# A change to a kernel

A Trainium2 kernel in Tile. Each change is traced through the code before it is run; then its result is given, and at the end why.

## The inputs

From the reference program:

~~~python
D_MODEL = 1024
BATCH = 1
SEQ = 512
DEPTH = 1
HEAD_DIM = 64
FOX_HEADS = 8
FOX_WIDTH = FOX_HEADS * HEAD_DIM
DIFF_HEADS = 4
DIFF_QK_WIDTH = DIFF_HEADS * 2 * HEAD_DIM
DIFF_V_DIM = 2 * HEAD_DIM
DIFF_V_WIDTH = DIFF_HEADS * DIFF_V_DIM
IN_WIDTH = 3 * FOX_WIDTH + FOX_HEADS + 2 * DIFF_QK_WIDTH + DIFF_V_WIDTH + 2 * D_MODEL
MEM_LEN = 256
CROSS_HEADS = 4
CROSS_WIDTH = CROSS_HEADS * HEAD_DIM
N_GROUPS = 4
EXPERTS_PER_GROUP = 8
N_EXPERTS = N_GROUPS * EXPERTS_PER_GROUP
TOP_K = 2
D_FF_EXPERT = 512
MOE_BLOCK = 256
Q_BLOCK = 128
ROPE_THETA = 10000.0
NORM_EPS = 1e-6
SUBLN_EPS = 1e-5
FGATE_BIAS_INIT = 3.0
kernel_name = 'hybrid_fox_diffattn_hmoe_block'
~~~

The reference program's inputs, by name, type and shape:

~~~text
x: float32 [1, 512, 1024]
mem: float32 [1, 256, 1024]
positions: int32 [1, 512]
g_mix: float32 [1, 1024]
w_in: float32 [1, 1024, 5128]
b_fgate: float32 [1, 8]
w_branch_a: float32 [1, 512, 1024]
w_branch_b: float32 [1, 512, 1024]
w_out: float32 [1, 1024, 1024]
lambda_q1: float32 [1, 64]
lambda_k1: float32 [1, 64]
lambda_q2: float32 [1, 64]
lambda_k2: float32 [1, 64]
g_diff_sub: float32 [1, 128]
g_cross: float32 [1, 1024]
g_mem: float32 [1, 1024]
w_cq: float32 [1, 1024, 256]
w_ckv: float32 [1, 1024, 512]
w_co: float32 [1, 256, 1024]
g_ffn: float32 [1, 1024]
w_group: float32 [1, 1024, 4]
b_group: float32 [1, 4]
w_expert: float32 [1, 1024, 32]
b_expert: float32 [1, 32]
w_exp_gate: float32 [1, 32, 1024, 512]
w_exp_up: float32 [1, 32, 1024, 512]
w_exp_down: float32 [1, 32, 512, 1024]
g_final: float32 [1024]
~~~

## The kernel

This version passes the check below. Parts that the changes do not touch are left out, as marked.

~~~python
import math
from contextlib import ExitStack
from fractions import Fraction
import concourse.bass as bass
import concourse.tile as tile
from concourse import mybir
from concourse.bass import ds
from concourse._compat import with_exitstack
F32 = mybir.dt.float32
F32R = mybir.dt.float32r
BF = mybir.dt.bfloat16
I32 = mybir.dt.int32
AF = mybir.ActivationFunctionType
OP = mybir.AluOpType
AX = mybir.AxisListType
P = 128
D = 1024
S = 512
NT = S // P
KD = D // P
MEM = 256
NE = 32
CAP = 64
QUAD = 4
NEG = -1.0e30
NPG = 18
NLD = 3
NPG2 = 4
RING = 15
EARLY = {10: "Z", 11: "Y"}
FF = 512
LAM0 = 0.8 - 0.6 * math.exp(-0.0)
@with_exitstack
# ... lines 34 to 40 stand in the diff
    cp = ctx.enter_context(tc.tile_pool(name="cp", bufs=1))
    pgp = ctx.enter_context(tc.tile_pool(name="pgp", bufs=NPG))
    ps = ctx.enter_context(tc.tile_pool(name="ps", bufs=1, space=bass.MemoryType.PSUM))
    ctx.enter_context(tc.manual_schedule())
    wstack, cstack = ExitStack(), ExitStack()
    c2 = cstack.enter_context(tc.tile_pool(name="c2", bufs=1, side="right"))
    c1 = wstack.enter_context(tc.tile_pool(name="c1", bufs=1))
    wk = wstack.enter_context(tc.tile_pool(name="wk", bufs=2))
    def page(shape, dt, name):
        return pgp.tile(list(shape), dt, name=name, tag="pg")
    bufs = {"w": 7, "pt": 5, "xn": 3, "tiny": 32, "ld": NLD}
    def work(shape, dt, name, tag="w"):
        return wk.tile(list(shape), dt, name=name, tag=tag, bufs=bufs[tag])
    def half(shape, dt, name):
        return work(shape, dt, name, "pt")
    def big(name, shape=(P, D), dt=F32, tag="xn"):
# ... lines 57 to 59 left out
    def bank(name, tag):
        return ps.tile([P, 512], F32, name=name, tag=tag, bufs={"a": 2, "s": 4, "y": 2}[tag])
    def bcast(ap, n):
        return bass.AP(tensor=ap.tensor, offset=ap.offset, ap=[[0, P], [1, n]])
    xv = x[0].rearrange("(t p) d -> p t d", p=P)
    X = [page([P, 2, D], F32, f"x{i}") for i in range(2)]
    def xt(t):
        return X[t // 2][:, t % 2]
    def gvec(src, name, tag="xn"):
        t = big(name, tag=tag)
        nc.sync.dma_start(t, bcast(src, D))
        return t
    gm = c1.tile([P, KD], F32, name="gm")
    nc.scalar.dma_start(gm, small_g)
    sma = c1.tile([P, 409], F32, name="sma")
    gcc, bf, invf, gsub = (sma[:, a:b] for a, b in ((8, 16), (16, 24), (24, 56), (376, 377)))
# ... lines 76 to 83 stand in the diff
    A.preload_act_table_set("natural_log_exp_and_others")
    XT = [page([P, 2, KD, P], F32, f"xT{i}") for i in range(2)]
    def xT(t, k0=0, n=KD):
        return XT[t // 2][:, t % 2, k0:k0 + n]
    def xt_load(t, k0=0, n=KD):
        nc.sync.dma_start(xT(t, k0, n), x_t[t].rearrange("p (k s) -> p k s", k=KD)[:, k0:k0 + n])
    xt_load(0, 0, 4)
    class Stream:
        def __init__(self):
# ... lines 93 to 95 left out
            self.scale, self.new, self.land, self.ahead = {}, {}, {}, {}
        def add(self, src, k, n):
            self.spec.append((src, k, n))
            return len(self.spec) - 1
        def load(self, upto):
            while self.loaded < min(upto, 2 * len(self.spec), self.done + self.ahead.get(self.loaded // 2, NLD)):
                i, j = divmod(self.loaded, 2)
                src, k, n = self.spec[i]
                sl = slice(j * k // 2, (j + 1) * k // 2)
                if i in self.land:
                    if j == 0:
                        self.land[i] = page([P, k, n], F32, f"wr{i}")
                    raw = self.land[i][:, sl]
# ... lines 109 to 111 left out
                nc.sync.dma_start(raw, src[:, sl])
                if i in self.scale:
                    V.tensor_tensor(raw, raw, self.scale[i][:, sl, None].to_broadcast([P, k // 2, n]), op=OP.mult)
                self.loaded += 1
        def split(self, upto):
            while self.done < min(upto, 2 * len(self.spec)):
                i, j = divmod(self.done, 2)
                self.load(self.done + 1)
                _, k, n = self.spec[i]
                if j == 0:
                    self.hl[i] = [self.new.get((i, u), page)([P, k, n], F32R, f"w{u}{i}") for u in "hl"]
                hi, lo = self.hl[i]
                sl = slice(j * k // 2, (j + 1) * k // 2)
                n = k // 2 // 2 if self.done < 2 else k // 2
                for k0 in range(0, k // 2, n):
                    d = slice(sl.start + k0, sl.start + k0 + n)
# ... lines 128 to 138 left out
    def split(hi, lo, src):
        A.activation(hi, src, AF.Copy)
        V.tensor_tensor(lo, src, hi.bitcast(F32), op=OP.subtract)
    W = Stream()
    def wcols(col):
        return W.add(w_inp[(col - 8 * (col > 1536)) // 256].rearrange("p (k n) -> p k n", k=KD), KD, 256)
# ... lines 145 to 157 left out
    c_dv[1] = wcols(2824)
    W.load(1)
    xt_load(0, 4, 4)
    W.load(2)
    for t in range(1, NT):
        xt_load(t)
    W.load(3)
    nc.sync.dma_start(sma, small_a)
# ... lines 166 to 172 stand in the diff
    V.tensor_scalar(identf, jp, 0.0, None, op0=OP.is_equal)
    epsd = cp.tile([P, 1], F32, name="epsd")
    G.memset(epsd, 1e-6)
    onesf = c1.tile([P, P], F32, name="onesf")
    G.memset(onesf, 1.0)
    onesb = c2.tile([P, P], BF, name="onesb")
    G.memset(onesb, 1.0)
    rT = c1.tile([P, NT], F32, name="rT")
    RT = c1.tile([P, S], F32, name="RT")
    def rsqrt(ss, n, inv_n, eps, name):
        v = tiny([P, n], name + "_v")
        G.tensor_scalar(v, ss, inv_n, eps, op0=OP.mult, op1=OP.add)
# ... lines 185 to 198 left out
        V.scalar_tensor_tensor(t, yf, v, yf, op0=OP.mult, op1=OP.mult)
        V.tensor_scalar(t, t, -0.5, 1.5, op0=OP.mult, op1=OP.add)
        y2 = tiny([P, 1], f"{name}_z") if y2 is None else y2
        V.tensor_tensor(y2, yf, t, op=OP.mult)
        return y2
    def rms_stat(src, name, pool=False, out=None):
        junk = work([P, D], BF, name + "_j")
        ss = tiny([P, 1], name + "_ss")
        A.activation(junk, src, AF.Square, accum_out=ss)
        ln = tiny([P, 1], name + "_ln")
        A.activation(ln, ss, AF.Ln, scale=1.0 / D, bias=epsd)
        r0 = tiny([P, 1], name + "_r0")
        A.activation(r0, ln, AF.Exp, scale=-0.5)
        v = tiny([P, 1], name + "_v")
        if not pool:
            V.tensor_scalar(v, ss, 1.0 / D, 1e-6, op0=OP.mult, op1=OP.add)
            return newton(r0, v, name, out)
        G.tensor_scalar(v, ss, 1.0 / D, 1e-6, op0=OP.mult, op1=OP.add)
        t, y = tiny([P, 1], name + "_t"), tiny([P, 1], name + "_z")
        G.tensor_tensor(t, r0, v, op=OP.mult)
        G.tensor_tensor(t, t, r0, op=OP.mult)
        G.tensor_scalar(t, t, -0.5, 1.5, op0=OP.mult, op1=OP.add)
        G.tensor_tensor(y, r0, t, op=OP.mult)
        return y
    def t4(dst, src, n=4):
        for j in range(n):
            PE.transpose(dst[:, j * P:(j + 1) * P], src[:, j * P:(j + 1) * P], identf)
    def mm3(o, lh, ll, rh, rl, first, last):
        PE.matmul(o, lh, rh, start=first, stop=False)
        PE.matmul(o, lh, rl, start=False, stop=False)
        PE.matmul(o, ll, rh, start=False, stop=last)
# ... lines 230 to 232 left out
    HH = [page([P, 4, S], F32R, f"hh{q}") for q in range(2)]
    HL = [page([P, 4, S], F32R, f"hl{q}") for q in range(2)]
    def hk(H, k, sl=slice(0, S)):
        return H[k // 4][:, k % 4, sl]
    fv = page([P, NT, 512], F32, "fv")
    def nat_unit(chunk, t, dst, d0, name, nt=1, tag="a"):
        wh, wl = W.use(chunk, t // 2)
        o = bank(f"{name}p{t}", tag)
        for i in range(nt):
            sl = slice((t + i) * P, (t + i + 1) * P)
            gemm(o[:, 256 * i:256 * i + 256], KD, lambda k: hk(HH, k, sl), lambda k: hk(HL, k, sl),
                 lambda k: wh[:, k, :], lambda k: wl[:, k, :])
        def evac():
            for i in range(nt):
                A.activation(dst[:, t + i, d0:d0 + 256], o[:, 256 * i:256 * i + 256], AF.Copy, scale=rT[:, t + i:t + i + 1])
        return evac
    def t_unit(chunk, j, evac, name):
        wh, wl = W.use(chunk, j)
        o = bank(f"{name}p{j}", "a")
        sl = slice(j * P, (j + 1) * P)
        gemm(o, KD, lambda k: wh[:, k, sl], lambda k: wl[:, k, sl], lambda k: hk(HH, k), lambda k: hk(HL, k))
        return lambda: evac(j, o)
    def h_split(t, qs=(0, 1)):
        sl = slice(t * P, (t + 1) * P)
        for q in qs:
            split(HH[q][:, :, sl], HL[q][:, :, sl], xT(t, 4 * q, 4))
    def h_gain(t, k0=0, n=KD):
        v = xT(t, k0, n)
        V.tensor_tensor(v, v, gm[:, k0:k0 + n, None].to_broadcast([P, n, P]), op=OP.mult)
# ... lines 262 to 264 left out
    for i in range(14):
        PE.matmul(warm[:, 0:P], identf, identf, start=True, stop=True)
# ... lines 267 to 275 left out
    for t in range(NT):
        evs.append(nat_unit(c_fv[0], t, fv, 0, "fv0", tag="as"[t // 2]))
# ... lines 278 to 292 left out
    for k in range(KD):
        PE.matmul(pz[0:16, :], lg[:, k, :], hk(HH, k), start=(k == 0), stop=False)
        PE.matmul(pz[0:16, :], lg[:, k, :], hk(HL, k), start=False, stop=(k == KD - 1))
    pR = bank("pR", "y")
    for t in range(NT):
        PE.matmul(pR[:, t * P:(t + 1) * P], rT[:, t:t + 1].to_broadcast([P, P]), identf, start=True, stop=True)
# ... lines 299 to 301 left out
    zT = work([16, S], F32, "zT")
    V.tensor_tensor(zT, pz[0:16, :], RT[0:16], op=OP.mult)
    fqk = {}
    def fox_unit(c, w, j):
        if c not in fqk:
            fqk[c] = [page([P, 2, 2, S], F32R, f"fqk{c}{u}") for u in "hl"]
        h, l = (t[:, w, j] for t in fqk[c])
        sc = 0.125 if w == 0 else 1.0
        def evac(j, o):
            v = work([P, S], F32, f"fn{w}{c}{j}")
            V.tensor_tensor(v, o, RT, op=OP.mult)
            A.activation(h, v, AF.Copy, scale=sc)
# ... lines 314 to 317 left out
    for t in range(NT):
        PE.transpose(pzt[:, t * 16:t * 16 + 16], zT[:, t * P:(t + 1) * P], identf[0:16, 0:16])
# ... lines 320 to 322 left out
    V.tensor_tensor(zt, zv[:, :, 0:8], bf[:, None, :].to_broadcast([P, NT, 8]), op=OP.add)
# ... lines 324 to 330 left out
    A.activation(lna, ea, AF.Ln, bias=1.0)
    logf = work([P, NT, 8], F32, "logf")
    V.scalar_tensor_tensor(logf, zf, 0.0, lna, op0=OP.min, op1=OP.subtract)
    trif = c1.tile([P, P], F32, name="trif")
    V.tensor_scalar(trif, jp, 0.0, None, op0=OP.is_ge)
    identb = c1.tile([P, P], BF, name="identb")
    V.tensor_scalar(identb, jp, 0.0, None, op0=OP.is_equal)
    maskb = c1.tile([P, P], BF, name="maskb")
    V.tensor_scalar(maskb, jp, 0.0, NEG, op0=OP.is_gt, op1=OP.mult)
    ltb = c2.tile([P, P], BF, name="ltb")
    V.tensor_scalar(ltb, jp, 0.0, None, op0=OP.is_ge)
    cT = big("cT", (64, S), F32R)
    jm = c1.tile([64, 8], F32, name="jm")
    G.iota(jm, pattern=[[-1, 8]], base=0, channel_multiplier=1, allow_small_or_imprecise_dtypes=True)
# ... lines 345 to 348 left out
    V.tensor_tensor(sel8, jm, jm2, op=OP.add)
# ... lines 350 to 352 left out
    for u in range(NT):
        PE.matmul(pc[:, 8 * u:32], onesf if u else trif, logf[:, 0:NT - u].rearrange("p t c -> p (t c)"),
# ... lines 355 to 360 left out
    for t in range(NT):
        PE.transpose(pct[0:8, t * P:(t + 1) * P], cq[:, t, :], identf)
    ev()
    A.activation(cT[0:8], pct[0:8, :], AF.Copy)
# ... lines 365 to 373 left out
    def rotary_angles():
        G.tensor_scalar(gcc, gcc, 0.125, None, op0=OP.mult)
        G.tensor_tensor(wr, wr, gfc[:, :, None].to_broadcast([P, KD, 36]), op=OP.mult)
        rot["sc"] = page([P, 16, P], F32, "rt")
# ... lines 378 to 380 left out
        G.tensor_tensor(ang, pf[:, :, None].to_broadcast([P, NT, 32]), invf[:, None, :].to_broadcast([P, NT, 32]),
# ... lines 382 to 391 left out
        G.tensor_tensor(k, k, kh, op=OP.subtract)
# ... lines 393 to 400 left out
    def rotary_tables():
# ... lines 402 to 404 left out
        G.tensor_tensor(z2, hf, hf, op=OP.mult)
# ... lines 406 to 412 left out
        G.tensor_tensor(sp, sp, hf, op=OP.mult)
        cn = horner([(-1.0) ** i / math.factorial(2 * i) for i in range(8)], scratch(10))
        sn = scratch(7)
        G.tensor_tensor(sn, sp, cn, op=OP.mult)
        G.tensor_scalar(sn, sn, 2.0, None, op0=OP.mult)
        cs = scratch(8)
        G.tensor_tensor(cs, sp, sp, op=OP.mult)
        G.tensor_scalar(cs, cs, -2.0, 1.0, op0=OP.mult, op1=OP.add)
        for i, (src, nm) in enumerate(((cs, "c"), (sn, "s"))):
            d4 = rot["sc"][:, 12 * i:12 * i + 4].rearrange("p t (a b) -> p t a b", b=32)
            G.tensor_copy(d4, src[:, :, None, :].to_broadcast([P, NT, 4, 32]))
            rot["d4" + nm] = d4
    def rotary_spread():
        r = big("rot", (P, 2, S))
# ... lines 427 to 433 left out
    def lam_calc():
        V.tensor_scalar(gs8, gsub, 1.0 - LAM0, None, op0=OP.mult)
        es = []
        for i in range(2):
# ... lines 438 to 442 left out
            es.append(e)
        V.scalar_tensor_tensor(lam, es[0], LAM0, es[1], op0=OP.add, op1=OP.subtract)
    YAH = page([P, 4, S], F32R, "yah")
    YAL = page([P, 4, S], F32R, "yal")
    def qk_mm(banks, rows, d, j, q0, n):
        for u, w in ((0, 0), (0, 1), (1, 0)):
            for o, r0 in zip(banks, rows):
                r = slice(r0, r0 + 64)
                PE.matmul(o[:, 0:n], d[u][r, 0, j, q0:q0 + P], d[w][r, 1, j, 0:n], start=(u + w == 0), stop=False)
    class Fox:
# ... lines 453 to 455 left out
        def prep(self):
            st = Fox.state[self.pr] = {"cb": big(f"cb{self.pr}", (P, 2, S))}
            for i in range(2):
                o = bank(f"cbp{self.pr}{i}", "s")
                h = 2 * self.pr + i
                PE.matmul(o, sel8[:, h:h + 1].to_broadcast([64, P]), cT, start=True, stop=True)
                A.activation(st["cb"][:, i, :], o, AF.Copy)
        def scores(self):
# ... lines 464 to 467 left out
            for i in range(2):
                PE.matmul(self.banks[i][:, b * P:n], identb, maskb, start=False, stop=True)
        def soft(self):
            pr, b, n = self.pr, self.b, self.n
            st = Fox.state[pr]
# ... lines 473 to 483 left out
            for i in range(2):
                A.activation(self.p[i][:, 0:n], self.p[i][:, 0:n], AF.Exp, bias=bi[:, i:i + 1],
                             accum_out=self.ls[:, i:i + 1])
        def combine(self):
            ri = tiny([P, 2], f"ri{self.pr}{self.b}")
            V.reciprocal(ri, self.ls)
            for i in range(2):
                p = self.p[i][:, 0:self.n]
                V.tensor_scalar(p, p, ri[:, i:i + 1], None, op0=OP.mult)
# ... lines 493 to 502 left out
        def av(self):
            pr, b = self.pr, self.b
            st = Fox.state[pr]
# ... lines 506 to 518 left out
    def swap_matrix():
        for i in range(4):
            sl = slice(32 * i, 32 * i + 32)
# ... lines 522 to 543 left out
    class Diff:
# ... lines 545 to 555 left out
        def soft(self):
# ... lines 557 to 561 left out
            for i in range(4):
# ... lines 563 to 565 left out
                A.activation(t[:, 0:n], self.banks[i][:, 0:n], AF.Exp, bias=bi[:, i:i + 1], scale=0.125,
                             accum_out=ls[:, i:i + 1])
                p.append(t)
            self.p, self.ls = p, ls
        def combine(self):
            g, b, n = self.g, self.b, self.n
            ri = tiny([P, 4], f"dr{g}{b}")
            V.reciprocal(ri, self.ls)
            rl = tiny([P, 4], f"dm{g}{b}")
            V.tensor_scalar(rl, ri, lam, None, op0=OP.mult)
            for u in range(2):
                p1, p2 = self.p[2 * u], self.p[2 * u + 1]
                V.tensor_scalar(p2[:, 0:n], p2[:, 0:n], rl[:, 2 * u + 1:2 * u + 2], None, op0=OP.mult)
                V.scalar_tensor_tensor(p1[:, 0:n], p1[:, 0:n], ri[:, 2 * u:2 * u + 1], p2[:, 0:n],
                                       op0=OP.mult, op1=OP.subtract)
# ... lines 581 to 609 left out
        def scale(self):
# ... lines 611 to 633 left out
    def mem_stat():
        ss = tiny([P, 2], "nm_ss")
        for t in range(2):
            junk = work([P, D], BF, f"nm{t}_j")
# ... lines 638 to 642 left out
    def mem_trans(t):
# ... lines 644 to 646 left out
        sl = slice(t * P, (t + 1) * P)
# ... lines 648 to 654 left out
    def kv_unit(i, j):
# ... lines 656 to 660 left out
        sl = slice(j * P, (j + 1) * P)
# ... lines 662 to 694 left out
    def branch_unit(br_, c, j):
# ... lines 696 to 698 left out
        sl = slice(j * P, (j + 1) * P)
        gemm(o, 4, lambda k: wh[:, k, sl], lambda k: wl[:, k, sl], lambda k: YH[:, k, :], lambda k: YL[:, k, :])
        def evac():
# ... lines 702 to 710 left out
            for i in range(2):
                sl = slice(i * S // 2, (i + 1) * S // 2)
# ... lines 713 to 758 left out
    W.scale[c_cq] = gcc
# ... lines 760 to 763 left out
    its = [Fox(pr, b) for pr in range(4) for b in range(NT)] + [Diff(g, b) for g in range(2) for b in range(NT)]
# ... lines 765 to 769 left out
    prev = fin = done = rows = None
    W.lazy = True
    Fox(0, 0).prep()
    for n, it in enumerate(its):
# ... lines 774 to 817 left out
        done, prev, fin = prev, it, fin2
# ... lines 819 to 841 left out
    pg2 = ctx.enter_context(tc.tile_pool(name="pg2", reuse_waits="tile", bufs=NPG2))
    gq = ctx.enter_context(tc.tile_pool(name="gq", reuse_waits="tile", bufs=1))
    wk = wstack.enter_context(tc.tile_pool(name="wk2", reuse_waits="tile", bufs=2))
    bufs = {"w": 1, "tiny": 32, "q": 2, "qt": 1, "y": 2, "hT": 2, "R": NT}
# ... lines 846 to 848 left out
    def out_unit(t, c, *more):
# ... lines 850 to 855 left out
        for u in (t, *more):
            if more:
                out_part(o[u], u, wh, wl, KD - 1)
            xs = xt(u)[:, 256 * c:256 * c + 256]
            V.tensor_tensor(xs, o[u], xs, op=OP.add)
    def out_part(o, t, wh, wl, k):
        sl = slice(t % 2 * P, (t % 2 + 1) * P)
# ... lines 863 to 879 left out
        A.activation(q, o, AF.Copy, scale=CX["nc", t])
# ... lines 881 to 894 left out
    def cross_soft(t):
# ... lines 896 to 899 left out
        for i in range(2):
# ... lines 901 to 903 left out
            for m in range(2):
                A.activation(p[i][:, m, :], b[:, m * MEM:(m + 1) * MEM], AF.Exp, bias=mx[:, 2 * i + m:2 * i + m + 1],
                             accum_out=ls[:, 2 * i + m:2 * i + m + 1])
# ... lines 907 to 932 left out
    def cross_out(t):
        wh, wl = W.hl[c_co]
        y = CX["yT", t]
        for c in range(2):
            o = bank(f"co{t}{c}", "a")
            sl = slice(512 * c, 512 * c + 512)
            gemm(o, 2, lambda k: y[:, 0, k], lambda k: y[:, 1, k], lambda k: wh[:, k, sl], lambda k: wl[:, k, sl])
            xs = xt(t)[:, sl]
            V.tensor_tensor(xs, o, xs, op=OP.add)
    L = cp.tile([P, NT, 36], F32, name="L")
    def ffn_split(t):
        if t % 2 == 0:
            for u in "hl":
                CX[u, t // 2] = page([P, 2, D], F32R, f"hn{u}{t // 2}")
        h, l = CX["h", t // 2][:, t % 2], CX["l", t // 2][:, t % 2]
        r = CX["nf", t]
        A.activation(h, xt(t), AF.Copy, scale=r)
        V.scalar_tensor_tensor(l, xt(t), r, h.bitcast(F32), op0=OP.mult, op1=OP.subtract)
# ... lines 951 to 958 left out
    def router(t):
        hT = CX["hT", t]
        o = bank(f"lg{t}", "yyaa"[t])
        for k in range(KD):
            PE.matmul(o[0:36, 0:P], wr[:, k], hT[:, k], start=(k == 0), stop=(k == KD - 1))
# ... lines 964 to 966 left out
    def router_t(t):
        o = bank(f"lgt{t}", "yyaa"[t])
        PE.transpose(o[:, 0:36], CX["lT", t], identf[0:36, 0:36])
        V.scalar_tensor_tensor(L[:, t], o[:, 0:36], CX["nf", t], br, op0=OP.mult, op1=OP.add)
    def iota(shape, pattern, base, mult, name, pool=cp):
        t = pool.tile(shape, F32, name=name)
        G.iota(t, pattern=pattern, base=base, channel_multiplier=mult, allow_small_or_imprecise_dtypes=True)
        return t
    down4 = iota([P, 4], [[-1, 4]], 8, 0, "down4", c2)
    down32 = iota([P, NE], [[-1, NE]], 64, 0, "down32", c2)
    slot_f = iota([P, CAP], [[1, CAP]], 1, 0, "slot_f")
# ... lines 978 to 980 left out
    G.tensor_tensor(slot_p, slot_p, ge64, op=OP.add)
    identr = cp.tile([NE, NE], BF, name="identr")
    G.tensor_copy(identr, identf[0:NE, 0:NE])
    Mb = c2.tile([P, NT, NE], BF, name="Mb")
    Wh = [cp.tile([P, NT, NE], F32, name=f"Wh{i}") for i in range(2)]
    mm_ = cp.tile([P, NT, 3], F32, name="mm_")
    def route(t):
        R = work([P, 4, NE + 4], F32, f"R{t}", "R")
        el, ec, pn, e2 = (R[:, i, 0:NE] for i in range(4))
        g1, gp = R[:, 0, NE:NE + 4], R[:, 1, NE:NE + 4]
        gi, k0, k1 = (R[:, 2, NE + i:NE + i + 1] for i in range(3))
# ... lines 992 to 998 left out
        def top(k, v):
            return lambda: V.tensor_reduce(k, v, axis=AX.X, op=OP.max)
        def compare(out, v, k, op, by=None):
            return lambda: V.tensor_scalar(out, v, k, by, op0=op, **({} if by is None else {"op1": OP.mult}))
        return [
# ... lines 1004 to 1007 left out
            masked(el, L[:, t, 4:36], gp[:, :, None].to_broadcast([P, 4, 8]), m0),
# ... lines 1009 to 1023 left out
    rk = cp.tile([P, NT, NE], F32, name="rk")
    GQ, XG = {}, {}
    def ranks(t):
        if t == 0:
            CX["pr"] = bank("pr", "y")
        for u in range(t + 1):
            PE.matmul(CX["pr"][:, t * NE:(t + 1) * NE], ltb if u == t else onesb, Mb[:, u], start=(t == 0),
                      stop=(u == t), skip_group_check=True)
        V.tensor_tensor(rk[:, t], CX["pr"][:, t * NE:(t + 1) * NE], Mb[:, t], op=OP.mult)
    def onehot(q, t):
        if t == 0:
            GQ[q] = gq.tile([P, NT, QUAD, CAP], F32R, name="G", tag="G")
        V.tensor_tensor(GQ[q][:, t], rk[:, t, QUAD * q:QUAD * q + QUAD, None].to_broadcast([P, QUAD, CAP]),
                        slot_f[:, None, :].to_broadcast([P, QUAD, CAP]), op=OP.is_equal)
    def gather(q, kb, t, o, first):
        for u in "hl":
            PE.matmul(o, CX[u, t // 2][:, t % 2, kb * P:(kb + 1) * P], GQ[q][:, t].rearrange("p e s -> p (e s)"),
# ... lines 1041 to 1047 left out
    class Experts:
# ... lines 1049 to 1051 left out
        def fetch(self, new, e, i):
            if i < 4:
                t, w = new([P, 2, 2, FF], F32, f"gu{i}"), w_gu
            else:
                t, w, i = new([P, 2, 2, FF], F32, f"dn{i}"), w_dn, i - 4
# ... lines 1057 to 1059 left out
        def load(self, new):
            while self.next in EARLY:
                self.next += 1
            if self.next < 6 * NE:
# ... lines 1064 to 1066 left out
        def one(self, n, new):
            p, r = divmod(n, 12)
            a, i = (r // 4, r % 4) if r < 8 else (r % 2, 4 + (r - 8) // 2)
            if n < 6 * NE - 4:
# ... lines 1071 to 1073 left out
            if n < 6 * NE - 1:
                return
            es = (2 * p, 2 * p + 1)
            for j in range(2):
                for i in (4, 5):
                    for k in (slice(0, 1), slice(1, 2)) if (j, i) == (1, 5) else (slice(0, 2),):
                        for e in es:
                            src = w_dn[e, i - 4].rearrange("p (j k f) -> p j k f", j=2, k=2)
# ... lines 1082 to 1095 left out
    for step in """T0 N0 U20 Q0 U21 K0 T1 N1 U30 U22 W Q1 S0 M0 K1 U23 U31 N2 T2 S1 P0 Q2 M1 U32 A0 U33 K2 T3 O0 N3 S2
        M2 Q3 P1 X0 K3 F0 A1 S3 M3 P2 R0 O1 L0 P3 F1 z0.0 A2 X1 z0.1 z0.2 z0.3 z0.4
        z0.5 A3 z0.6 z0.7 z0.8 O2 z0.9 z0.10 z0.11 E E E E R1 z0.12 z0.13 H0 X2 F2 L1 r0 O3 o0 z1.0 z1.1 H1 z1.2 z1.3
# ... lines 1099 to 1104 left out
        elif f == "E":
            EX.load(page)
# ... lines 1107 to 1115 left out
        else:
            {"N": lambda t: x_stat(t, "nc"), "F": ffn_stat, "r": ranks, "o": lambda t: onehot(0, t), "X": x_trans, "T": cross_trans, "Q": cross_q, "K": cross_qt, "S": cross_scores, "P": cross_ptrans,
             "A": cross_av, "O": cross_out, "H": ffn_split, "R": router,
             "L": router_t}[f](t)
    for n in range(len(EX.pool), RING):
        EX.load(page2 if 10 <= n < 10 + NPG2 else page)
    pr = CX["pr"]
    for u in range(NT):
        PE.matmul(pr[:, NT * NE:NT * NE + NE], onesb, Mb[:, u], start=False, stop=(u == NT - 1),
                  skip_group_check=True)
    whl = cp.tile([P, NT, NE, 2], F32R, name="whl")
    cnti = cp.tile([1, NE + 1], I32, name="cnti")
    wstack.close()
    cstack.close()
    mk = ctx.enter_context(tc.tile_pool(name="mk", reuse_waits="tile", bufs=2))
    def mt(shape, name, dt=F32, bufs=2):
        return mk.tile(list(shape), dt, name=name, tag=name, bufs=bufs)
    for n, tag in EARLY.items():
        EX.pool[n] = lambda shape, dt, name, tag=tag: mt(shape, tag, dt, 1)
        EX.one(n, EX.pool[n])
    def weights():
        ge = mt([P, NT, 4], "ge", bufs=1)
        V.tensor_tensor(ge, L[:, :, 0:4], mm_[:, :, 2:3].to_broadcast([P, NT, 4]), op=OP.subtract)
        A.activation(ge, ge, AF.Exp)
        gw = mt([P, NT], "gw", bufs=1)
        V.tensor_reduce(gw, ge, axis=AX.X, op=OP.add)
        ex = mt([P, NT], "ex", bufs=1)
        V.tensor_tensor(ex, mm_[:, :, 1], mm_[:, :, 0], op=OP.subtract)
        A.activation(ex, ex, AF.Exp)
        V.scalar_tensor_tensor(gw, ex, 1.0, gw, op0=OP.add, op1=OP.mult)
        V.reciprocal(gw, gw)
        V.tensor_tensor(ex, gw, ex, op=OP.mult)
        for o, w in zip(Wh, (gw, ex)):
            V.tensor_tensor(o, o, w[:, :, None].to_broadcast([P, NT, NE]), op=OP.mult)
        V.tensor_tensor(Wh[0], Wh[0], Wh[1], op=OP.add)
        split(whl[:, :, :, 0], whl[:, :, :, 1], Wh[0])
        cnt = mt([1, NE + 1], "cnt", F32, 1)
        V.tensor_copy(cnt[:, 0:NE], pr[0:1, NT * NE:NT * NE + NE])
        V.tensor_reduce(cnt[:, NE:NE + 1], pr[0:1, NT * NE:NT * NE + NE], axis=AX.X, op=OP.max)
        V.tensor_copy(cnti, cnt)
    WS = {}
    mA = mt([P, 5, 256], "A", F32, 1)
    def gather_out(q, kb, o):
        if kb == 0:
            XG[q] = XG[q - 1] if q else page([P, KD, QUAD * CAP], F32, "xg")
        A.activation(XG[q][:, kb], o, AF.Copy, scale=gfc[:, kb:kb + 1])
    def gather_all(q, kb):
        o = bank(f"ga{kb}", "s")[:, 0:QUAD * CAP]
# ... lines 1164 to 1166 left out
    def slot_weights(q):
        o = bank("ws", "s")
        for i in range(2):
            for t in range(NT):
                PE.matmul(o[:, 4 * i:4 * i + 4], GQ[q][:, t, 2 * i:2 * i + 2].rearrange("p e s -> p (e s)"),
                          whl[:, t, QUAD * q + 2 * i:QUAD * q + 2 * i + 2].rearrange("p e u -> p (e u)"),
                          start=(i + t == 0), stop=(t == NT - 1), skip_group_check=True)
        w = mt([P, 2], "ws")
        for a in range(2):
            r = slice(CAP * a, CAP * a + CAP)
            V.tensor_reduce(w[r], o[r, 0:8].rearrange("p (i a u) -> p i a u", a=2, u=2)[:, :, a], axis=AX.X, op=OP.add)
        WS[2 * q], WS[2 * q + 1] = w[:, 0:1], w[:, 1:2]
    def gate_up(gu, xg, w, i):
        for j in range(2):
            for f in range(2):
                PE.matmul(gu[64 * f:64 * f + 64, :], xg(2 * i + j), w[:, :, j, 256 * f:256 * f + 256],
                          start=(i + j == 0), stop=(i + j == 4))
    def silu_mul(gu, th, h):
        A.activation(th, gu[:, 0:256], AF.Tanh, scale=0.5)
# ... lines 1186 to 1188 left out
    def hidden_t(h, hT):
        pt = bank("pth", "s")
        t4(pt, h, 2)
        A.activation(hT.rearrange("p a b s -> p (a b s)"), pt[:, 0:256], AF.Copy, scale=0.5)
# ... lines 1193 to 1195 left out
    def down(hT, w, f, y, js=(0, 1)):
        for j in js:
            for a in range(len(hT)):
                PE.matmul(y[j][64 * a:64 * a + 64, :], hT[a][:, f % 2, f // 2], w(a, f)[:, j, f % 2],
                          start=(f == 0), stop=(f == 3))
    def down_out(y, ws, rows, y2=None, js=(0, 1)):
        y2 = y2 or mt([P, 2, 2, FF], "Y", F32R, 1)
        yh, yl = y2[:, 0], y2[:, 1]
        for j in js:
            A.activation(yh[rows, j], y[j][rows], AF.Copy, scale=ws)
            V.scalar_tensor_tensor(yl[rows, j], y[j][rows], ws, yh[rows, j].bitcast(F32), op0=OP.mult, op1=OP.subtract)
        return yh[rows], yl[rows]
    at = xt
    def combine(y, oh, t):
        banks = [bank(f"cb{j}", "s") for j in range(2)]
        for u in range(2):
            for j in range(2):
                PE.matmul(banks[j], oh[:, t * P:(t + 1) * P], y[u][:, j], start=(u == 0), stop=(u == 1))
        for j in range(2):
            sl = slice(512 * j, 512 * j + 512)
            xs = at(t)[:, sl]
            V.tensor_tensor(xs, banks[j], xs, op=OP.add)
    rkT = mA[0:NE, 3].bitcast(BF)
    def slots_t(p):
        o = bank("oh", "s")
        for a in range(2):
            PE.matmul(o[64 * a:64 * a + 64, :], identr[:, 2 * p + a:2 * p + a + 1].to_broadcast([NE, CAP]), rkT,
                      start=True, stop=True)
        oh = mt([P, S], "ohT", F32R, 1)
        V.tensor_scalar(oh, o, slot_p, None, op0=OP.is_equal)
        return oh
    def ranks_t():
        prt = bank("prt", "y")
        for t in range(NT):
            PE.transpose(prt[0:NE, t * P:(t + 1) * P], rk[:, t], identf)
        A.activation(rkT, prt[0:NE, :], AF.Copy)
    def overflow():
        spare = NPG2 - sum(EX.pool[n] is page2 for n in range(6 * NE - 8, 6 * NE))
        mreg = nc.values_load(cnti[0:1, NE:NE + 1], min_val=0, max_val=S)
        with tc.If(mreg > CAP):
            with tc.For_i(0, NE, 1) as e:
                ce = nc.values_load(cnti[0:1, ds(e, 1)], min_val=0, max_val=S)
                with tc.If(ce > CAP):
                    pages = [EX.fetch(page2 if i < spare else page, e, i) for i in range(6)]
                    sa = page([P, 1024], F32, "sa")
                    so = page([P, 1024], F32R, "oho")
                    oh = so[0:CAP, 256:768]
                    sb = mA[:, 2, 0:16]
                    rke, wse = sb[:, 0:NT], sb[0:CAP, 4:5]
# ... lines 1245 to 1251 stand in the diff
                            V.tensor_tensor(g, rke[:, :, None].to_broadcast([P, NT, CAP]),
                                            slot_f[:, None, :].to_broadcast([P, NT, CAP]), op=OP.is_equal)
                            xg = sa[:, 256:768].rearrange("p (k s) -> p k s", k=KD)
                            for kb in range(KD):
                                o = bank("gao", "s")[:, 0:CAP]
                                for t in range(NT):
                                    for u in "hl":
                                        PE.matmul(o, CX[u, t // 2][:, t % 2, kb * P:(kb + 1) * P], g[:, t],
                                                  start=(t == 0 and u == "h"), stop=(t == NT - 1 and u == "l"))
                                V.tensor_scalar(xg[:, kb], o, gfc[:, kb:kb + 1], None, op0=OP.mult)
                            ow = bank("wso", "s")
                            for t in range(NT):
                                PE.matmul(ow[0:CAP, 0:2], g[:, t], wte[:, t], start=(t == 0), stop=(t == NT - 1))
                            V.tensor_reduce(wse, ow[0:CAP, 0:2], axis=AX.X, op=OP.add)
                            po = bank("poh", "s")
                            for t in range(NT):
                                PE.transpose(po[0:CAP, t * P:(t + 1) * P], g[:, t].bitcast(F32), identf)
                            V.tensor_copy(oh, po[0:CAP, :])
# ... lines 1270 to 1276 left out
                            y = down_out(y, wse, slice(0, CAP))
                            for t in range(NT):
                                combine(y, oh, t)
    xb = {}
    def x_bank(t):
        xb[t] = b = bank(f"xb{t}", "assy"[t])
        PE.matmul(b, identf, at(t)[:, 512:], start=True, stop=False)
    def first_rows(i):
        if i == 0:
            gather0(NT - 1, 0)
        if i == 1:
            ranks_t()
        if i < 3:
            gather0(NT - 1, i + 1)
# ... lines 1291 to 1308 stand in the diff
        more = q + 1 < NE // QUAD
        final = not more and qi == 1
        h = []
        for a in range(2):
            e = 2 * p + a
            sl = slice((2 * qi + a) * CAP, (2 * qi + a + 1) * CAP)
            gu = bank(f"gu{e}", "a")
            for i in range(4):
                if e == 0:
# ... lines 1318 to 1323 stand in the diff
                weights()
            h.append(silu_mul(gu, mA[:, 4 * a], mA[:, 4 * a]))
# ... lines 1326 to 1335 stand in the diff
            for t in range(NT):
                onehot(1, t)
        late = more and qi == 1
        for t in range(NT):
            if late:
                for kb in (2 * t, 2 * t + 1):
                    gather_all(q + 1, kb)
            if final and t < 3:
                x_bank(t)
            elif prev is not None and not final:
                combine(*prev, t)
            if t == 1:
                hT.append(hidden_t(h[1], slot4(mA[:, 2])))
# ... lines 1349 to 1351 left out
        y = [bank(f"yd{j}", "y") for j in range(2)]
        if final:
            break
        for f in range(4):
            down(hT, lambda a, f: EX.pages[2 * p + a, 4 + f // 2], f, y)
            if f % 2 == 1:
                EX.used(12 * p + 8 + f // 2 * 2, 12 * p + 9 + f // 2 * 2)
        prev = (down_out(y, WS[p], slice(0, P)), oh)
# ... lines 1360 to 1366 stand in the diff
            down(hT, lambda a, f: EX.pages[2 * p + a, 4 + f // 2], f, y, (j,))
    def rows(o, t, j, first):
        for u in range(2):
            PE.matmul(o, oh[:, t * P:(t + 1) * P], y2[:, u, j], start=first and u == 0, stop=(u == 1))
    def half_sum(t):
        b = bank(f"cl{t}", "sass"[t])
        rows(b, t, 0, True)
        xs = at(t)[:, 0:512]
        V.tensor_tensor(xs, b, xs, op=OP.add)
# ... lines 1376 to 1413 stand in the diff
    down_half(1, (0, 1))
# ... lines 1415 to 1439 stand in the diff
    1.0, 0.7498942017555237, 0.5623413324356079, 0.4216965138912201,
    0.3162277638912201, 0.23713737726211548, 0.17782793939113617, 0.1333521455526352,
    0.10000000149011612, 0.0749894231557846, 0.05623413249850273, 0.04216964915394783,
    0.03162277489900589, 0.023713737726211548, 0.017782794311642647, 0.013335213996469975,
    0.009999999776482582, 0.007498942315578461, 0.005623413249850273, 0.0042169648222625256,
    0.003162277629598975, 0.0023713738191872835, 0.0017782794311642647, 0.0013335214462131262,
# ... lines 1446 to 1452 stand in the diff
    import numpy as _np
    import concourse.bacc as _bacc
    import concourse.tile as _tile
    from concourse import mybir as _mybir
    from concourse.bass_utils import run_bass_kernel_spmd as _run
    nc = _bacc.Bacc("TRN2", target_bir_lowering=False, num_devices=1, dynamic_dma_scratch_size=1024)
    arrays, args = {}, []
    given = {n: _np.asarray(a) for n, a in inputs.items()}
    given["x_t"] = given["x"][0].reshape(NT, P, KD, P).transpose(0, 3, 2, 1).reshape(NT, P, KD * P)
    w = given["w_in"][0]
    w2 = _np.concatenate([w[:, :1536], w[:, 1544:]], axis=1)
    given["w_inp"] = w2.reshape(KD, P, 20, 256).transpose(2, 1, 0, 3).reshape(20, P, KD * 256)
    def cols(v):
        return v.reshape(-1, P).T
    def rows(v):
        return _np.broadcast_to(v.reshape(1, -1), (P, v.size))
    def tiles(v):
        return v.reshape(KD, P, -1).transpose(1, 0, 2).reshape(P, -1)
    pos = cols(given["positions"].reshape(-1).astype(_np.int32)).copy().view(_np.float32)
    small = [_np.zeros((P, 8), _np.float32), cols(given["g_cross"]), rows(given["b_fgate"]),
             rows(_np.array(_INV_FREQ, dtype=_np.float32))]
    small += [rows(given[n]) for n in ("lambda_q1", "lambda_k1", "lambda_q2", "lambda_k2")]
    small += [tiles(w[:, 1536:1544]), cols(given["g_diff_sub"]), pos, _np.zeros((P, 28), _np.float32)]
    given["small_g"] = cols(given["g_mix"])
# ... lines 1477 to 1483 stand in the diff
    given["w_dn"] = down.reshape(NE, 2, 2, P, 2, FF).transpose(0, 1, 3, 4, 2, 5).reshape(NE, 2, P, 4 * FF)
    for name in _INS:
        a = _np.ascontiguousarray(given[name])
        arrays[f"in_{name}_dram"] = a
        args.append(nc.dram_tensor(f"in_{name}_dram", a.shape, _mybir.dt.from_np(a.dtype), kind="ExternalInput").ap())
    for i, (shape, dtype) in enumerate(_OUTS):
        dt = _mybir.dt.from_np(_np.dtype(dtype))
        args.append(nc.dram_tensor(f"out_{i}_dram", shape, dt, kind="ExternalOutput").ap())
# ... lines 1492 to 1496 left out
~~~

## The check

Each version is built for the chip and then run in the instruction-level simulator with its race detector on. The run must end, and the outputs must be finite and agree with the reference within bounds. A version can fail by a data race, a semaphore race, a deadlock, NaN or inf, wrong values, a read of memory that it has not written, or a refusal by the build. The simulator fills memory that was never written with NaN and refuses most reads of bytes that still belong to an earlier tile. Tile gives a tile its slot at its first write; tiles of one tag take their slots in the order in which the code first writes them, while other ready work may be reordered; a deadlock over slots is found when the kernel is built.

## Change 1, to the kernel above

~~~diff
--- before.py
+++ after.py
@@ -34,7 +34,7 @@
 def tile_hybrid_block(
     ctx: ExitStack,
     tc: tile.TileContext,
-    x, mem, w_branch_a, w_branch_b, w_out, g_mem, w_cq, w_ckv, w_co, x_t, w_inp, small_g, small_a, small_b, small_c, w_gu, w_dn, out,
+    x, mem, w_branch_a, w_branch_b, w_out, g_mem, w_cq, w_ckv, w_co, x_t, w_inp, small_g, small_a, small_b, small_c, g_final, w_gu, w_dn, out,
 ):
     nc = tc.nc
     V, A, PE, G = nc.vector, nc.scalar, nc.tensor, nc.gpsimd
@@ -76,8 +76,7 @@
     lamv = sma[:, 56:312].rearrange("p (i c) -> p i c", c=64)
     lg_r = sma[:, 312:376].rearrange("p (k c) -> p k c", c=8)
     pos_i = sma[:, 377:381].bitcast(I32)
-    smc = cp.tile([P, 2 * KD], F32, name="smc")
-    gfc, gfn = smc[:, 0:KD], smc[:, KD:2 * KD]
+    gfc = cp.tile([P, KD], F32, name="gfc")
     smb = c2.tile([P, KD * 36 + 36], F32, name="smb")
     wr = smb[:, 0:KD * 36].rearrange("p (k c) -> p k c", c=36)
     br = smb[:, KD * 36:]
@@ -166,7 +165,7 @@
     for i in range(2):
         nc.sync.dma_start(X[i], xv[:, 2 * i:2 * i + 2])
     nc.sync.dma_start(smb, small_b)
-    nc.sync.dma_start(smc, small_c)
+    nc.sync.dma_start(gfc, small_c)
     jp = c1.tile([P, P], F32, name="jp")
     G.iota(jp, pattern=[[1, P]], base=0, channel_multiplier=-1, allow_small_or_imprecise_dtypes=True)
     identf = cp.tile([P, P], F32, name="identf")
@@ -1245,7 +1244,7 @@
                     V.tensor_copy(rke, rk[:, :, ds(e, 1)].rearrange("p t o -> p (t o)"))
                     wte = so[:, 768:776].rearrange("p (t u) -> p t u", u=2)
                     V.tensor_copy(wte, whl[:, :, ds(e, 1)].rearrange("p t o u -> p t (o u)"))
-                    for c in range(1, S // CAP):
+                    with tc.For_i(1, S // CAP, 1) as c:
                         with tc.If(ce > c * CAP):
                             V.tensor_scalar(rke, rke, -float(CAP), None, op0=OP.add)
                             g = so[:, 0:256].rearrange("p (t s) -> p t s", t=NT)
@@ -1291,18 +1290,6 @@
         for i in [0, 1] if i == 0 else [i + 1] if i < 3 else []:
             for j in range(2):
                 gather_out(0, 2 * i + j, CX["g0"][i][:, 256 * j:256 * j + 256])
-    gfin = []
-    def gain_rows():
-        dg = page([P, KD, P], F32, "dg")
-        ones = mA[:, 4, 0:P]
-        G.memset(ones, 1.0)
-        V.tensor_tensor(dg, identf[:, None, :].to_broadcast([P, KD, P]), gfn[:, :, None].to_broadcast([P, KD, P]),
-                        op=OP.mult)
-        gfin.append(gq.tile([P, D], F32, name="gfin", tag="G"))
-        for j in range(2):
-            o = bank(f"gf{j}", "s")
-            PE.matmul(o, ones, dg[:, 4 * j:4 * j + 4].rearrange("p a b -> p (a b)"), start=True, stop=True)
-            A.activation(gfin[0][:, 512 * j:512 * j + 512], o, AF.Copy)
     prev = None
     for p in range(NE // 2):
         q, qi = divmod(p, 2)
@@ -1318,6 +1305,8 @@
                     first_rows(i)
                 gate_up(gu, lambda k: XG[q][:, k, sl], EX.pages[e, i], i)
                 EX.used(12 * p + 4 * a + i)
+                if e == NE - 1:
+                    combine(*prev, i)
                 if e == NE - 1 and i == 0:
                     overflow()
             if e == 0:
@@ -1326,10 +1315,9 @@
             if a == 0 and more and qi == 0 and p > 0:
                 for t in range(NT):
                     onehot(q + 1, t)
-            if a == 0 and final:
-                gain_rows()
-                for t in range(NT):
-                    combine(*prev, t)
+            if a == 0 and p == NE // 2 - 2:
+                gfin = gq.tile([P, D], F32, name="gfin", tag="G")
+                nc.sync.dma_start(gfin, bcast(g_final, D))
         hT = [hidden_t(h[0], slot4(mA[:, 1]))]
         if p == 0:
             slot_weights(0)
@@ -1360,7 +1348,7 @@
     A.preload_act_table_set("natural_log_exp_and_others")
     ov = out[0].rearrange("(t p) d -> p t d", p=P)
     junk, junk2 = (page([P, 512], BF, f"junk{i}") for i in range(2))
-    st = mt([P, NT, 8], "st", bufs=1)
+    st = mt([P, 8, NT], "st", bufs=1)
     y2 = mt([P, 2, 2, FF], "Y", F32R, 1)
     def down_half(j, fs=range(4)):
         for f in fs:
@@ -1376,38 +1364,37 @@
     def half_stat(t):
         xs = at(t)[:, 0:512]
         if t < NT // 2:
-            A.activation(junk, xs, AF.Square, accum_out=st[:, t, 0:1])
+            A.activation(junk, xs, AF.Square, accum_out=st[:, 0, t:t + 1])
         else:
-            V.tensor_tensor_reduce(junk2, xs, xs, 1.0, 0.0, OP.mult, OP.add, st[:, t, 0:1])
-        G.tensor_scalar(st[:, t, 2:3], st[:, t, 0:1], 1.0 / D, 1e-6, op0=OP.mult, op1=OP.add)
+            V.tensor_tensor_reduce(junk2, xs, xs, 1.0, 0.0, OP.mult, OP.add, st[:, 0, t:t + 1])
     def half_gain(t):
         xs = at(t)[:, 0:512]
-        G.tensor_tensor(xs, xs, gfin[0][:, 0:512], op=OP.mult)
+        V.tensor_tensor(xs, xs, gfin[:, 0:512], op=OP.mult)
     def last(t):
         if t == NT - 1:
             x_bank(t)
         rows(xb[t], t, 1, False)
-        s1, q, ln, r0 = (st[:, t, i:i + 1] for i in range(1, 5))
-        A.activation(junk, xb[t], AF.Square, accum_out=s1)
-        A.activation(ln, s1, AF.Ln, scale=1.0 / D, bias=q)
+        A.activation(junk, xb[t], AF.Square, accum_out=st[:, 1, t:t + 1])
+    def mean(t):
+        s0, s1, q, v = (st[:, i, t:t + 2] for i in range(4))
+        V.tensor_scalar(q, s0, 1.0 / D, 1e-6, op0=OP.mult, op1=OP.add)
+        V.scalar_tensor_tensor(v, s1, 1.0 / D, q, op0=OP.mult, op1=OP.add)
+    def root(t):
+        v, ln, r0 = (st[:, i, t:t + 2] for i in range(3, 6))
+        A.activation(ln, v, AF.Ln)
         A.activation(r0, ln, AF.Exp, scale=-0.5)
     def factor(t):
-        s1, q, _, r0, v, w, r = (st[:, t, i:i + 1] for i in range(1, 8))
-        E = V if t in (0, NT - 1) else G
-        E.tensor_scalar(v, s1, 1.0 / D, q, op0=OP.mult, op1=OP.add)
-        E.tensor_tensor(w, r0, v, op=OP.mult)
-        E.tensor_tensor(w, w, r0, op=OP.mult)
-        E.tensor_scalar(w, w, -0.5, 1.5, op0=OP.mult, op1=OP.add)
-        E.tensor_tensor(r, r0, w, op=OP.mult)
+        v, _, r0, w, r = (st[:, i, t:t + 2] for i in range(3, 8))
+        V.tensor_tensor(w, r0, v, op=OP.mult)
+        V.tensor_tensor(w, w, r0, op=OP.mult)
+        V.tensor_scalar(w, w, -0.5, 1.5, op0=OP.mult, op1=OP.add)
+        V.tensor_tensor(r, r0, w, op=OP.mult)
     def norm(t):
-        r = st[:, t, 7:8]
+        r = st[:, 7, t:t + 1]
         xo = page([P, D], F32, "xo")
-        if t == 0:
-            V.tensor_scalar(xo[:, 0:512], at(t)[:, 0:512], r, None, op0=OP.mult)
-        else:
-            A.activation(xo[:, 0:512], at(t)[:, 0:512], AF.Copy, scale=r)
-        V.scalar_tensor_tensor(xo[:, 512:], xb[t], r, gfin[0][:, 512:], op0=OP.mult, op1=OP.mult)
-        for sl in (slice(0, 512), slice(512, D)) if t in (0, NT - 1) else (slice(0, D),):
+        A.activation(xo[:, 0:512], at(t)[:, 0:512], AF.Copy, scale=r)
+        V.scalar_tensor_tensor(xo[:, 512:], xb[t], r, gfin[:, 512:], op0=OP.mult, op1=OP.mult)
+        for sl in (slice(0, 512), slice(512, D)):
             nc.sync.dma_start(ov[:, t, sl], xo[:, sl])
     down_half(0)
     down_out(y, WS[p], slice(0, P), y2, (0,))
@@ -1415,25 +1402,28 @@
     for t in range(NT):
         if t == NT // 2:
             down_half(1, (2, 3))
+            half_gain(0)
+            half_gain(1)
             down_out(y, WS[p], slice(0, P), y2, (1,))
         half_sum(t)
         if t < NT // 2:
             half_stat(t)
-            half_gain(t)
     half_stat(2)
     half_stat(3)
+    last(0)
+    last(1)
+    mean(0)
+    last(2)
+    root(0)
     half_gain(2)
-    last(0)
+    last(3)
     factor(0)
+    half_gain(3)
     norm(0)
-    last(1)
-    factor(1)
-    last(2)
+    mean(2)
+    root(2)
+    norm(1)
     factor(2)
-    last(3)
-    half_gain(3)
-    norm(1)
-    factor(3)
     norm(2)
     norm(3)
 _INV_FREQ = (
@@ -1446,7 +1436,7 @@
     0.0010000000474974513, 0.0007498941849917173, 0.000562341301701963, 0.0004216965171508491,
     0.0003162277571391314, 0.00023713737027719617, 0.00017782794020604342, 0.0001333521504420787,
 )
-_INS = ['x', 'mem', 'w_branch_a', 'w_branch_b', 'w_out', 'g_mem', 'w_cq', 'w_ckv', 'w_co', 'x_t', 'w_inp', 'small_g', 'small_a', 'small_b', 'small_c',
+_INS = ['x', 'mem', 'w_branch_a', 'w_branch_b', 'w_out', 'g_mem', 'w_cq', 'w_ckv', 'w_co', 'x_t', 'w_inp', 'small_g', 'small_a', 'small_b', 'small_c', 'g_final',
         'w_gu', 'w_dn']
 _OUTS = [((1, 512, 1024), 'float32')]
 def kernel(**inputs):
@@ -1477,7 +1467,7 @@
     given["small_a"] = _np.concatenate(small, axis=1)
     given["small_b"] = _np.concatenate([tiles(_np.concatenate([given["w_group"][0], given["w_expert"][0]], axis=1)),
                                         rows(given["b_group"]), rows(given["b_expert"])], axis=1)
-    given["small_c"] = _np.concatenate([cols(given["g_ffn"]), cols(given["g_final"])], axis=1)
+    given["small_c"] = cols(given["g_ffn"])
     gate, up, down = (_np.asarray(inputs[n])[0] for n in ("w_exp_gate", "w_exp_up", "w_exp_down"))
     gu = _np.stack([w.reshape(NE, 4, 2, P, FF) for w in (gate, up)], axis=2)
     given["w_gu"] = gu.transpose(0, 1, 4, 2, 3, 5).reshape(NE, 4, P, 4 * FF)
~~~

### Trace

**Step 1. The hunks in order.**
- Signature, `_INS`: adds `g_final` between `small_c` and `w_gu`, in both lists.
- `smc` [P,16] becomes `gfc` [P,8] in `cp`; `gfn` goes; the DMA from `small_c` and the host's `small_c` shrink to 8 columns.
- `overflow`: the Python loop over `c` becomes `tc.For_i(1, S // CAP, 1)`.
- `gain_rows` goes: page `dg`, ones in `mA[:, 4]`, two "s" banks, `gfin` under tag "G".
- Expert loop: `combine(*prev, i)` enters the `i` loop at `e == NE - 1`, ahead of `overflow()`; the four combines at `a == 0 and final` go.
- `gfin` is taken from tag "G" at p = 14, a = 0, and filled by a broadcast DMA.
- `st` becomes [P, 8, NT]; the tail computes statistics in pairs on V and A; `half_gain` moves to V; the final order changes.

**Step 2. Names and shapes of the gain.** The argument order matches `_INS` on both sides: `small_c, g_final, w_gu, w_dn`. `nc.sync.dma_start(gfc, small_c)` moves [128,8] into [128,8]. `gfc` keeps its earlier readers (`gfc[:, :, None]`, `gfc[:, kb:kb + 1]`). The printed uses of `gfn` were in the removed block. `bcast(g_final, D)` reads 1024 elements with partition step 0. A source may repeat, and `gfin` is [P,1024], so shapes agree.

**Step 3. Does taking slot "G" at p = 14 collide with `GQ[7]`?** `gq` has bufs=1 and `GQ[q]` uses the same tag. `onehot(q + 1, t)` runs for even p with `more`, so `GQ[7]` is written at p = 12. Its gathers are `gather_all(7, kb)` at p = 13, where `late` is true. The place of `slot_weights(7)` is not printed; only `slot_weights(0)` is. If it lay after the new DMA, slot G could be stuck. That part stays open and is not used for the verdict.

**Step 4. The moved combines, run by hand.** At p = 14: q = 7, qi = 0, `more` = 8 < 8 = False, `final` = False. So the line `prev = (down_out(y, WS[p], slice(0, P)), oh)` runs. There `down_out` has `y2=None`, hence `mt([P, 2, 2, FF], "Y", F32R, 1)`: tag "Y", one slot. Call this tile Y14. `prev[0]` is its `yh` and `yl` views.

At p = 15: q = 7, qi = 1, `final` = True. For a = 0, e = 30 the combines are gone. For a = 1, e = 31:
- i = 0: `gate_up`, then `combine(*prev, 0)`, which reads Y14 in `PE.matmul(banks[j], oh[...], y[u][:, j], ...)`; then `overflow()`.
- i = 1: `gate_up`, `combine(*prev, 1)`, reading Y14.
- i = 2 and i = 3: the same for t = 2 and 3.

So three of the four combines lie after the whole of `overflow()` in the written order.

**Step 5. Does `overflow` take tag "Y"?** Inside its innermost block stands `y = down_out(y, wse, slice(0, CAP))`. No `y2` is passed, so `y2 or mt([P, 2, 2, FF], "Y", F32R, 1)` makes a new tile, Yov, in the same tag with bufs=1. Its first write is `A.activation(yh[rows, j], ...)` inside the conditional. To get the slot, Y14 has to be released, and Tile's release depends on all accessors of a tile. The last accessors of Y14 are now the matmuls of `combine(*prev, 1)` to `combine(*prev, 3)`, written after the `If`.

**Step 6. Can the order resolve itself?** The kernel enters `tc.manual_schedule()`. An `If` block is scheduled as one discrete unit; instructions outside cannot be interleaved with those inside. So the later combines cannot slip in between the start of the `If` and Yov's first write.

Could they run entirely before the `If`? They are on PE after `gate_up` of i = 1..3, and their V additions touch `at(t)`, which the `combine(y, oh, t)` inside `overflow` also reads and writes. The written order puts those accesses of X after the block, so that dependency blocks the hoist as well.

The cycle is: Yov's write waits for the release of Y14; that release waits for the combines of t = 1, 2, 3; those stand behind the `If`; the `If` cannot finish without Yov. Whether the branch would be taken at run time is irrelevant, because the allocation is made when the kernel is built.

In the version before the change, `for t in range(NT): combine(*prev, t)` stood at `a == 0 and final`, before e = 31, so Y14 had no reader left when `overflow()` came.

**Step 7. The new `For_i`.** `ce > c * CAP` compares two runtime values. `rke` and `wte` are written before the loop, and `rke` drops by 64 each trip, so ranks 65 to 128 become 1 to 64 at c = 1, and the seventh trip, c = 7, serves ranks 449 to 512. If a trip is skipped, so are all later ones, since `ce` is fixed, so the subtraction under the `If` keeps step. The loop also traces Yov once instead of seven times, but once is enough for Step 6. The back edge is a full barrier by default, which orders trips on `sa`, `so` and the banks.

**Step 8. PSUM for the combines.** Each takes two banks of tag "s" (four slots). `gu` for e = 31 stays open in an "a" bank, a separate bank, so a `start=True` in an "s" bank does not clear its bits.

**Step 9. The tail.** `half_stat(0)` and `half_stat(1)` read the left half before `half_gain(0)` and `half_gain(1)`. For t = 2 and 3 the stats precede the gains too. `mean(0)` needs `st[:, 0, 0:2]` and `st[:, 1, 0:2]`, written by `half_stat` and `last` of t = 0 and 1. It writes rows 2 and 3; `root` reads 3 and writes 4 and 5; `factor` reads 3 and 5 and writes 6 and 7; `norm` reads row 7. `mean(2)` follows `last(2)` and `last(3)`. The mean's sum is s0/D + 1e-6 + s1/D, as before. V reading PSUM in `norm` has a single PSUM tensor input, `xb[t]`, with `gfin` in SBUF; the Trainium skill's PSUM page allows one. No fault found here.

**Step 10. Weighing.** The tail and the gain close from printed lines; the G slot stays partly unseen. The Y slot does not close: Y14 has readers after `overflow()`, and `overflow()` itself claims the only Y slot. This does not depend on data, and it arises at scheduling, before any simulation. The forecast is a slot deadlock reported by the build.

Verdict before the run: it deadlocks (chance of passing: 4 in 100).

### Result

The version deadlocked.

~~~text
DeadlockException: Deadlock detected!
Tile Y_8149 (needed by I-7954, BassTileConditionalBlock from kernel.py::1234) is waiting for a slot of tag 'Y' (without tag= or offset=, a tile's tag is its name) of pool 'mk' (bufs=1); all of that tag's slots are held by Y_7902.
If the tiles on a line above must be live at the same time, raise bufs= for their tag or give some of them another tag.
  line 1482, in kernel: with _tile.TileContext(nc) as tc:
~~~

## Trying a fix

Steps 4 to 6 found it: Y_7902, holding the one slot of 'Y' in 'mk', is Y14; Y_8149 is Yov, needed by conditional I-7954 at line 1234. A repair must put all four readers of Y14 before `overflow()`; expert 30's loop does so and keeps the interleaving.

~~~diff
--- before.py
+++ after.py
@@ -1306,5 +1306,5 @@
                 gate_up(gu, lambda k: XG[q][:, k, sl], EX.pages[e, i], i)
                 EX.used(12 * p + 4 * a + i)
-                if e == NE - 1:
+                if e == NE - 2:
                     combine(*prev, i)
                 if e == NE - 1 and i == 0:
~~~

At e = 30, `prev` already holds the result of p = 14, and i = 0 to 3 covers all four tiles, so Y14 can be released before the conditional. Each combine takes two of four "s" banks while `gu` sits in "a". No space is added. The left-out place of `slot_weights(7)` and the nested loop with the new tail remain risks; a pass is likely. Chance of passing: 83 in 100.

The patched version passed the check.

The pass bears out the cause, though only within the check; the patched version was not run on a chip. It cures the fault; in the code the combines are now interleaved with expert 30's `gate_up` instead of expert 31's. "A repair must put all four readers" is too strong: a tile of another tag passed as `y2` to the `down_out` in `overflow()`, or a second slot for "Y", would let readers stay after the block, if there is space. `overflow()` placed after the `i` loop is another way to put all four before it. All of these are untested.

## Why change 1 failed

A tile's slot comes free only after all its accessors, and a conditional block is scheduled as one unit. So a block that claims a tag with one slot has to come after the last use of the tile that holds it, unless that use is free to be scheduled ahead of the block. This rests on `bufs=1` in the default of `down_out` and on Tile's release rule.

On a chip. The build stops while the instructions are being ordered, so no program exists and nothing reaches a chip.

The trace in hindsight. The forecast was right, by the real cause; Steps 4 to 6 decided it. Three of four combines after the block, seven trips of the new loop, and ranks 449 to 512 at c = 7 all recount as written. One reason in Step 6 is false: the accesses of X hold back only the V additions, while the readers of the "Y" tile are the matmuls, which do not touch X. Those matmuls write banks of tag "s", which the block also claims and which are first written in code order, so Step 6's conclusion stands. Step 3 left open whether the "G" slot would be free at p = 14; the patched version passed with that `gfin` unchanged, which settles it for the check. The same pass covers the build of the new `For_i` and the reordered tail within the check. Whether the check's inputs give any expert more than `CAP` rows, so that the body of that loop runs at all, is not printed.

To carry over. When a tile's last uses come to stand after a conditional block, list the tags which that block claims, helper defaults included, and check for each whether the slots that are not held by tiles used after the block are enough for it.
